# Transformer block with gated recurrence, forgetting attention, cross-attention and squared-ReLU MLP

A Trainium2 kernel in Tile, and a series of changes to it. Each change is traced through the code, then its result is given.

The kernel takes 512 tokens of width 1024 through a gated recurrence and forgetting attention, a cross-attention over `mem`, and an MLP, and normalises the result. Weights before the MLP arrive as panels listed in `specs`: `next_panel` keeps `stream` two panels ahead of use, `load_unit` loads each half of most panels, usually into a `wr` tile, and ScalarE and VectorE split it into `hi` and `lo` parts in the four-slot pools `whp` and `wlp`. TensorE runs in written order and forms most products from three matmuls on these parts into PSUM tiles. Large products use seven block products in place of eight, so some weight operands are sums of blocks, mostly built by GpSimd DMAs with `accum_op=ALU.add`. Dependencies between tile accesses give the semaphore waits, and some DMAs are also held by `keep_in_program_order`.

## The inputs

The reference program's inputs, by name, type and shape:

~~~text
x: float32 [1, 512, 1024]
mem: float32 [1, 256, 1024]
norm_mix_g: float32 [1, 1024]
w_in: float32 [1, 1024, 3592]
fox_f_bias: float32 [1, 8]
hgrn_lb_logits: float32 [2, 512]
hgrn_norm_g: float32 [1, 128]
w_out: float32 [1, 1024, 1024]
norm_x_g: float32 [1, 1024]
norm_mem_g: float32 [1, 1024]
w_xq: float32 [1, 1024, 1024]
w_xkv: float32 [1, 1024, 2048]
w_xo: float32 [1, 1024, 1024]
norm_ff_g: float32 [1, 1024]
w1: float32 [1, 1024, 4096]
w2: float32 [1, 4096, 1024]
final_norm_g: float32 [1024]
~~~

## The kernel

This version passes the check below. Parts that the changes do not touch are left out, as marked.

~~~python
from collections import deque
from contextlib import ExitStack, nullcontext
import concourse.bass as bass
import concourse.tile as tile
from concourse import mybir
from concourse._compat import with_exitstack
from concourse.masks import make_identity
F32 = mybir.dt.float32
R = mybir.dt.float32r
U8 = mybir.dt.uint8
AF = mybir.ActivationFunctionType
ALU = mybir.AluOpType
AX = mybir.AxisListType
P = 128
S = 512
NT = S // P
D = 1024
KC = D // P
M = 256
WT = 256
FH = 8
FD = 64
DFF = 4096
HG = 512
EPS = 1e-6
H1, H2, B0 = 1.0, 1.6, 3.0
GF = 5
WARM, WARM2 = 7, 4
P1, P2, P3, P4, PW = 20, 20, 20, 10, -20
MT, NF = 2, 1
F1, F2, F3, F4, B1 = 1.6, 3.2, 1.5, 1.0, 2.0
FX = (4.4, 4.4, 5.4, 5.4), (3.3, 3.9, 4.5, 5.1)
X1, X2, X3, X4 = 1.5, 2.0, 1.5, 2.0
NEG = -3.0e38
SEVEN = (1, 2, 3, 4, 5, 6, 7)
RAWS, HB, LOADS = 5, 4, 8
COPIES = {12: 2, 19: 1, 20: 0, 24: 1}
PACE = (178.0, 4.7), (301.0, 11.5)
@with_exitstack
def emit(
    ctx: ExitStack,
    tc: tile.TileContext,
    x: bass.AP,
# ... lines 44 to 60 left out
):
# ... lines 62 to 66 left out
    cp = ctx.enter_context(tc.tile_pool(name="cp", bufs=1))
    wrp = ctx.enter_context(tc.tile_pool(name="wrp", bufs=2))
    whp = ctx.enter_context(tc.tile_pool(name="whp", bufs=4))
    wlp = ctx.enter_context(tc.tile_pool(name="wlp", bufs=4))
    ap_ = ctx.enter_context(tc.tile_pool(name="ap", bufs=4))
    s4p = ctx.enter_context(tc.tile_pool(name="s4p", bufs=12))
    k4p = ctx.enter_context(tc.tile_pool(name="k4p", bufs=4))
    q2p = ctx.enter_context(tc.tile_pool(name="q2p", bufs=4))
    t4p = ctx.enter_context(tc.tile_pool(name="t4p", bufs=1))
    t2p = ctx.enter_context(tc.tile_pool(name="t2p", bufs=10))
    s3p = ctx.enter_context(tc.tile_pool(name="s3p", bufs=3))
    smp = ctx.enter_context(tc.tile_pool(name="smp", bufs=16))
    drp = ctx.enter_context(tc.tile_pool(name="drp", bufs=1, space=bass.MemoryType.DRAM))
    mmp = ctx.enter_context(tc.tile_pool(name="mmp", bufs=3, space=bass.MemoryType.PSUM))
    pvp = ctx.enter_context(tc.tile_pool(name="pvp", bufs=1, space=bass.MemoryType.PSUM))
    scp = ctx.enter_context(tc.tile_pool(name="scp", bufs=2, space=bass.MemoryType.PSUM))
    trp = ctx.enter_context(tc.tile_pool(name="trp", bufs=2, space=bass.MemoryType.PSUM))
    def act_tile(name):
        return ap_.tile([P, KC, S], R, tag="act", name=name)
    def s4(shape, name, dt=F32):
        return s4p.tile([P] + shape, dt, tag="s4", name=name)
    def k4(shape, name, dt=F32):
        return k4p.tile([P] + shape, dt, tag="k4", name=name)
    def q2(name):
        return q2p.tile([P, S], R, tag="q2", name=name)
    def t4(name):
        return t4p.tile([P, D], F32, tag="t4", name=name)
    def t2(name, dt=F32, shape=(S,)):
        return t2p.tile([P] + list(shape), dt, tag="t2", name=name)
    def sm(n, name):
        if n > 8:
            return s3p.tile([P, n], F32, tag="s3", name=name, padded_shape=[P, 32])
        return smp.tile([P, n], F32, tag="sm", name=name, padded_shape=[P, 8])
    def mm(name, shape=(S,)):
        return mmp.tile([P] + list(shape), F32, tag="mm", name=name)
    def pvt(name):
        return pvp.tile([P, S], F32, tag="pv", name=name)
    def sc(name, shape=(S,)):
        return scp.tile([P] + list(shape), F32, tag="sc", name=name)
    def tr(name, shape=(S,)):
        return trp.tile([P] + list(shape), F32, tag="tr", name=name)
    def f(a):
        return a.bitcast(F32)
    def panel(w, n0):
        return [(slice(0, WT), w[:, n0 : n0 + WT].rearrange("(k p) n -> p k n", p=P))]
    def wide(w, *n0s):
        n = S // len(n0s)
        return [
            [(slice(i * n, (i + 1) * n), w[k0 * P : (k0 + 4) * P, n0 : n0 + n].rearrange("(k p) n -> p k n", p=P)) for i, n0 in enumerate(n0s)]
            for k0 in (0, 4)
        ]
    specs = []
    for n0 in (2056, 2312, 1544, 1800, 1024):
        specs.append(panel(w_in, n0))
    GORDER = ("1", "5", "6", "3", "7", "2", "4")
    def block0(rc):
        r, c = int(rc[0]), int(rc[1])
        return w_in[r * S : (r + 1) * S, 2568 + c * S : 2568 + (c + 1) * S].rearrange("(k p) n -> p k n", p=P)
    specs += [lambda name=name: product_unit(name) for name in GORDER]
    specs[4].append((slice(WT, WT + FH), w_in[:, 1536:1544].rearrange("(k p) n -> p k n", p=P)))
    def pair(p):
        return [
            (slice(0, P), w_in[:, p * P : (p + 1) * P].rearrange("(k p) n -> p k n", p=P)),
            (slice(P, 2 * P), w_in[:, 512 + p * P : 512 + (p + 1) * P].rearrange("(k p) n -> p k n", p=P)),
        ]
    specs += [pair(0), pair(1), panel(w_in, 1024 + WT), pair(2), *wide(w_xkv, D), pair(3), *wide(w_xkv, D + S)]
    LATE = len(specs)
    for j in range(4):
        specs.append(panel(w_xkv, j * WT))
    for w in (w_out, w_xq, w_xo):
        for j in range(4):
            specs.append(panel(w, j * WT))
    NG = DFF // HG
    stream = []
    state = {"used": 0, "halves": 0}
    copies, copied = deque(), set()
    UW, UK = WT + FH, KC // 2
    def new_parts(shape, name):
        pad = [P, UK * (UW + FH)]
        hi = whp.tile([P, shape[0] * shape[1]], R, tag="wh", name=f"wh{name}", padded_shape=pad)
        lo = wlp.tile([P, shape[0] * shape[1]], R, tag="wl", name=f"wl{name}", padded_shape=pad)
        return [t.rearrange("p (k n) -> p k n", k=shape[0]) for t in (hi, lo)]
    def split_of(hi, lo, raw):
        def split(what="hl"):
            at = None
            if "h" in what:
                at = ac.activation(hi, raw, AF.Copy)
            if "v" in what:
                ve.tensor_copy(hi, raw)
            if "l" in what:
                at_lo = ve.tensor_tensor(lo, raw, f(hi), ALU.subtract)
                return at or at_lo
            return at
        return split
    def load_unit(name, spec, ks, parts=1, between=None):
        nw = max(sl.stop for sl, _ in spec)
        uk = ks.stop - ks.start
        hi, lo = new_parts([uk, nw], name)
        state["halves"] += 1
        if len(stream) >= LATE and state["halves"] % 3 == 0:
            raw_ = t4(f"wr{name}")
        else:
            raw_ = wrp.tile([P, uk * nw], F32, tag="wr", name=f"wr{name}", padded_shape=[P, UK * UW])
        raw_ = raw_.rearrange("p (k n) -> p k n", k=uk)
        nk = uk // parts
        splits = []
        for q in range(parts):
            qs, src_ks = slice(q * nk, (q + 1) * nk), slice(ks.start + q * nk, ks.start + (q + 1) * nk)
            for sl, src in spec:
                dma = nc.sync.dma_start(raw_[:, qs, sl], src[:, src_ks, :])
                if len(stream) == 4:
                    tc.keep_in_program_order(dma)
            if between is not None:
                between(q)
            for _ in range(next((n for at, n in reversed(COPIES.items()) if len(stream) >= at), 0)):
                if copies:
                    tc.keep_in_program_order(copies.popleft()())
            splits.append(split_of(hi[:, qs, :], lo[:, qs, :], raw_[:, qs, :]))
        return (hi, lo), splits
    def load_next(parts=2, between=None):
        i = len(stream)
        if i >= len(specs):
            return []
        if callable(specs[i]):
            return specs[i]()
        units, splits = [], []
        uk = specs[i][0][1].shape[1] // 2
        for n in range(2):
            note = None if between is None else (lambda q, n=n: between(n * parts // 2 + q))
            unit, some = load_unit(f"{i}{'ab'[n]}", specs[i], slice(n * uk, (n + 1) * uk), parts // 2, note)
            units.append(unit)
            splits += some
        stream.append(tuple([u[x] for u in units] for x in range(2)))
        return splits
    raw0, sums7 = {}, []
    def load_block(name, rc, tiles):
        raw0[name] = tiles
        for u, t in enumerate(tiles):
            tc.keep_in_program_order(nc.sync.dma_start(t, block0(rc)[:, 2 * u : 2 * u + 2, :]))
    def early_sum():
        load_block("5", "00", [s4p.tile([P, 2, S], F32, tag="s4", name=f"wrs5{u}") for u in "ab"])
        for u in range(2):
            tc.keep_in_program_order(gp.dma_start(raw0["5"][u], block0("01")[:, 2 * u : 2 * u + 2, :], accum_op=ALU.add))
    def second_sum():
        t = t4("wrs6b").rearrange("p (k n) -> p k n", k=2)
        load_block("6", "11", [s4p.tile([P, 2, S], F32, tag="s4", name="wrs6a"), t])
        for u in range(2):
            tc.keep_in_program_order(gp.dma_start(raw0["6"][u], raw0["5"][u], accum_op=ALU.add, max_dma_last_dim=2048))
    def third_sum():
        for k in range(4):
            tc.keep_in_program_order(gp.dma_start(sums7[k], block0("11")[:, k, :], accum_op=ALU.add))
    def fourth_sum():
        for u in range(2):
            tc.keep_in_program_order(gp.dma_start(raw0["6"][u], block0("10")[:, 2 * u : 2 * u + 2, :], accum_op=ALU.add))
    def product_unit(name):
        parts = [new_parts([2, S], f"{len(stream)}{u}") for u in "ab"]
        stream.append(tuple([u[x] for u in parts] for x in range(2)))
        if name in "13":
            pad = [P, UK * UW]
            tiles = [wrp.tile([P, 2 * S], F32, tag="wr", name=f"wr0{name}{u}", padded_shape=pad) for u in "ab"]
            load_block(name, "00" if name == "1" else "11", [t.rearrange("p (k n) -> p k n", k=2) for t in tiles])
        if name == "1":
            for k in range(4):
                t = q2p.tile([P, S], F32, tag="q2", name=f"wrs7{k}")
                tc.keep_in_program_order(nc.sync.dma_start(t, block0("01")[:, k, :]))
                sums7.append(t)
        jobs = []
        for u in range(2):
            hi, lo = parts[u]
            if name == "7":
                jobs += [split_of(hi[:, k, :], lo[:, k, :], sums7[2 * u + k]) for k in range(2)]
                continue
            raw = raw0[{"2": "5", "4": "6"}.get(name, name)][u]
            jobs.append(split_of(hi, lo, raw))
        if name == "3":
            jobs.append(fourth_sum)
        if name in "24":
            jobs += [lambda: tc.keep_in_program_order(copies.popleft()())] * 4
        if name == "3":
            jobs.append(lambda: load_block("5", "10", raw0["5"]))
        return jobs
    def next_panel():
        while len(stream) < min(state["used"] + 2, len(specs)):
            for split in load_next():
                with ahead(PW):
                    split()
        r = stream[state["used"]]
        state["used"] += 1
        return r
    def chunk(t, k, sl):
        if isinstance(t, list):
            n = KC // len(t)
            return t[k // n][:, k % n, sl]
        return t[:, k, sl]
    def gemm_fm(ps, wt, col, ahi, alo, n=S, order=range(KC), begun=False):
        whi, wlo = wt
        sl = slice(col, col + P)
        for n_, k in enumerate(order):
            hi, lo = chunk(ahi, k, slice(0, n)), chunk(alo, k, slice(0, n))
            wh, wl = chunk(whi, k, sl), chunk(wlo, k, sl)
            te.matmul(ps, wh, hi, start=n_ == 0 and not begun, stop=False)
            te.matmul(ps, wh, lo, start=False, stop=False)
            at = te.matmul(ps, wl, hi, start=False, stop=k == order[-1])
            yield presum.tick(3 * n / 2400, at)
    def gemm_tm(ps, wt, ahi, alo, tb, nk=KC):
        whi, wlo = wt
        sl = slice(tb * P, (tb + 1) * P)
        for k in range(nk):
            hi, lo = chunk(ahi, k, sl), chunk(alo, k, sl)
            n = whi[0].shape[2]
            wh, wl = chunk(whi, k, slice(0, n)), chunk(wlo, k, slice(0, n))
            te.matmul(ps, hi, wh, start=k == 0, stop=False)
            te.matmul(ps, hi, wl, start=False, stop=False)
            at = te.matmul(ps, lo, wh, start=False, stop=k == nk - 1)
            yield presum.tick(3 * n / 2400, at)
    def gemm_wide(pss, ahi, alo, done):
        for half in range(2):
            whi, wlo = next_panel()
            for u in range(2):
                for tb, ps in enumerate(pss):
                    sl = slice(tb * P, (tb + 1) * P)
                    for kk in range(2):
# ... lines 289 to 296 left out
    def ahead(n):
        return tc.high_priority(offset=n) if n else nullcontext()
    class Fill:
        def __init__(self):
            self.q = deque()
            self.credit = 0.0
        def add(self, gen, name=None):
            self.q.append((gen, name))
# ... lines 305 to 311 left out
        def run(self, us):
            self.credit += us
            while self.credit > 0 and self.q:
                self.credit -= self.step()
            if not self.q:
                self.credit = 0.0
        def until(self, name):
            while any(n == name for _, n in self.q):
                self.credit -= self.step()
            self.credit = max(self.credit, 0.0)
    def fill_rest(fl):
        while fl.q:
            yield fl.step()
    fill = Fill()
    def run_now(gen):
        for _ in gen:
            pass
    ctx.enter_context(tc.manual_schedule(engines={mybir.EngineType.PE}))
    ident = cp.tile([P, P], F32, name="ident")
    make_identity(nc, ident)
    xt = ap_.tile([P, NT, D], F32, tag="act", name="xt")
    gmr = t2("gmr", F32, (P,))[0:KC, :]
    ac.dma_start(gmr, norm_mix_g[0].rearrange("(k p) -> k p", p=P))
    def load_x(g, n=WT):
        gs = slice(g, g + n)
        nc.sync.dma_start(xt[:, :, gs], x[:, gs].rearrange("(t p) n -> p t n", p=P))
    def more_x(q):
        if q == 0:
            load_x(P, P)
        if q < 3:
            load_x((q + 1) * WT)
# ... lines 343 to 356 left out
    mhalf = cp.tile([P, 8], F32, name="mhalf")
    ve.memset(mhalf, -0.5)
    ones = cp.tile([P, 1], F32, name="ones")
# ... lines 360 to 376 left out
    mku = cp.tile([P, 2, 6, 32], U8, name="mku")
# ... lines 378 to 388 left out
    id64 = cp.tile([P, 64], F32, name="id64")
    gp.tensor_tensor(id64, ident[:, 0:64], ident[:, 64:128], op=ALU.add)
    tri = cp.tile([P, 2, P], F32, name="tri")
    gp.memset(tri, 1.0)
    gp.affine_select(out=tri[:, 0, :], in_=tri[:, 0, :], compare_op=ALU.is_ge, fill=0.0, base=0, pattern=[[1, P]], channel_multiplier=-1)
    park = ap_.tile([P, KC, S], F32, tag="act", name="park")
    parked = set()
    hn_hi, hn_lo = act_tile("hn_hi"), act_tile("hn_lo")
    xTd = drp.tile([4, P, 2, S], F32, name="xTd")
    SUMS = {"5": ("00", "01"), "7": ("01", "11"), "6": ("11", "5")}
    def block1(g, rc):
        r, c = int(rc[0]), int(rc[1])
        n0 = g * HG + c * WT
        return w1[r * S : (r + 1) * S, n0 : n0 + WT].rearrange("(k p) n -> p k n", p=P)
    def block2(g, rc):
        r, c = int(rc[0]), int(rc[1])
        k0 = g * HG + r * 2 * P
        return w2[k0 : k0 + 2 * P, c * S : (c + 1) * S].rearrange("(k p) n -> p k n", p=P)
    wsum = {}
    def sum_jobs(kind, g):
        block, shape = (block1, [P, UK, WT]) if kind == "u" else (block2, [P, 2, S])
        for name in SUMS:
            wsum[kind, g, name] = drp.tile(shape, F32, name=f"ws{kind}{g}{name}")
        def first(name):
            dma = nc.sync.dma_start(wsum[kind, g, name], block(g, SUMS[name][0]))
            copied.add((kind, g, name))
            return dma
        def sums():
            for name, (_, b) in SUMS.items():
                while (kind, g, name) not in copied:
                    copies.popleft()()
                src = wsum[kind, g, b] if b in SUMS else block(g, b)
                more = {"max_dma_last_dim": 2048} if b in SUMS else {}
                yield gp.dma_start(wsum[kind, g, name], src, accum_op=ALU.add, **more)
        return [lambda name=name: first(name) for name in SUMS], sums()
    class Presum:
        def __init__(self):
            self.jobs, self.spent, self.next, self.at = deque(), 0.0, PACE[0][0], None
        def emit(self):
            while self.jobs:
                dma = next(self.jobs[0], None)
                if dma is None:
                    self.jobs.popleft()
                    continue
                sync = mybir.DependencyInfo(mybir.DependencyClass.Sync, mybir.DependencyReason.DATA)
                tc.add_manual_dep(dma.ins, self.at.ins.name, sync, reason="presum")
                if self.spent >= PACE[-1][0]:
                    tc.keep_in_program_order(dma)
                if len(self.jobs) > 1:
                    self.jobs[0], self.jobs[1] = self.jobs[1], self.jobs[0]
                return dma
        def tick(self, us, at):
            self.spent, self.at = self.spent + us, at
            while self.jobs and self.spent >= self.next:
                gap = next(gap for begin, gap in reversed(PACE) if self.next >= begin)
                if gap is None:
                    self.next = min(begin for begin, _ in PACE if begin > self.next)
                    continue
                self.emit()
                self.next += gap
            return us
    presum = Presum()
    sets = []
    for g in range(DFF // HG):
        if g + 1 in SEVEN:
            sets.append(sum_jobs("u", g + 1))
        sets.append(sum_jobs("d", g))
    for i in range(0, len(sets), 2):
        for some in zip(*(c for c, _ in sets[i : i + 2])):
            copies.extend(some)
    presum.jobs.extend(j for _, j in sets)
    ms0 = sm(NT, "ms0")
    gv = cp.tile([P, 33], F32, name="gv")
    lmx, lden = sm(4, "lmx"), sm(4, "lden")
    le = cp.tile([P, 2, 4], F32, name="le")
    lb, oml = cp.tile([P, 4], F32, name="lb"), cp.tile([P, 4], F32, name="oml")
    xps = {}
    def x_T(c):
        xps[c] = (tr, sc, pvt)[(0, 0, 1, 1, 2, 0, 0, 1)[c]](f"xn{c}")
        for tb in range(NT):
            te.transpose(xps[c][:, tb * P : (tb + 1) * P], xt[:, tb, c * P : (c + 1) * P], ident)
    def x_hi(c):
        ac.activation(hn_hi[:, c, :], xps[c], AF.Identity, scale=g_mix[:, c : c + 1])
    def x_lo(c):
        ve.scalar_tensor_tensor(hn_lo[:, c, :], xps[c], g_mix[:, c : c + 1], f(hn_hi[:, c, :]), op0=ALU.mult, op1=ALU.subtract)
# ... lines 474 to 482 left out
    def x_sq(tb):
        junk = s4([D], f"x0j{tb}")
        if tb < 2:
            ac.activation(junk, xt[:, tb, :], AF.Square, scale=1.0 / 32.0, accum_out=ms0[:, tb : tb + 1])
        else:
            ve.tensor_tensor_reduce(out=junk, in0=xt[:, tb, :], in1=xt[:, tb, :], scale=1.0 / D, scalar=0.0, op0=ALU.mult, op1=ALU.add, accum_out=ms0[:, tb : tb + 1])
    gmp = pvt("gmp")[:, 0:KC]
    te.transpose(gmp, gmr, ident[0:KC, 0:KC])
    g_mix = cp.tile([P, KC], F32, name="g_mix")
    with tc.manual_schedule(engines={mybir.EngineType.Activation, mybir.EngineType.DVE}):
# ... lines 493 to 504 left out
        def first_rows(w, a, start):
            for i in range(2):
                te.matmul(gfps[i], chunk(w, 0, slice(i * P, (i + 1) * P)), a[:, 0, :], start=start, stop=False)
# ... lines 508 to 555 left out
        r0t = cp.tile([P, 2, NT], F32, name="r0")
        r0, r16 = r0t[:, 0, :], r0t[:, 1, :]
        rstd_of(ms0, NT, "r0", r0)
        fb = cp.tile([P, FH], F32, name="fb")
# ... lines 560 to 564 left out
        rbc = cp.tile([P, S], F32, name="rbc")
# ... lines 566 to 570 left out
        for hp in range(2):
            Fg.append(s4([2, S], f"F{hp}"))
            Mv.append(s4([2, S], f"mov{hp}"))
            Sa.append(s4([2, S], f"sta{hp}"))
        def kt_(h):
            return (Sa, Mv)[h % 2][h // 2][:, h % 2, :]
        def qt_(h):
            return (Mv, Sa)[h % 2][h // 2][:, h % 2, :]
        sg = [t2(f"sg{h}") for h in range(4)]
        def gate(h):
            ve.tensor_tensor(sg[h], gfps[h], rbc, ALU.mult)
            ac.activation(sg[h], sg[h], AF.Sigmoid)
        def forget(h):
            F_ = Fg[h // 2][:, h % 2, :]
            ac.activation(F_, sg[h], AF.Identity, scale=oml[:, h : h + 1], bias=lb[:, h : h + 1])
            ac.activation(kt_(h), F_, AF.Identity, scale=-1.0, bias=1.0)
# ... lines 587 to 594 left out
        gate(2)
        for h in range(3):
            forget(h)
    g_x, g_mem, g_ff, g_h = gv[:, 0:8], gv[:, 8:16], gv[:, 16:24], gv[:, 24:25]
    gate(3)
    forget(3)
    mx_hi = act_tile("mx_hi")
    nr0 = sm(NT, "nr0")
    ve.tensor_scalar(nr0, r0, -1.0, None, op0=ALU.mult)
    hsum, hdif = {}, {}
    h1, h2 = slice(0, WT), slice(WT, S)
    def token_sums():
        for c in range(KC):
            ac.activation(park[:, c, :], park[:, c, :], AF.Identity, scale=g_mix[:, c : c + 1])
        A1a, A2a, A1b, A2b = (park[:, ks, h] for ks in (slice(0, 4), slice(4, 8)) for h in (h1, h2))
        for name in "5637":
            hdif[name] = k4([4, WT], f"hd{name}")
        ve.tensor_tensor(hdif["5"], A2b, A2a, ALU.subtract)
        ve.tensor_tensor(hdif["6"], hdif["5"], A1a, ALU.add)
        ve.tensor_tensor(hdif["3"], hdif["6"], A1b, ALU.subtract)
        ve.tensor_tensor(hdif["7"], A1a, A2a, ALU.subtract)
    def token_parts():
        hs = [t.rearrange("p k (h n) -> p (k h) n", h=2) for t in (mx_hi, mx_lo)]
        for i, name in enumerate("5637"):
            hi, lo = hsum[name] = [t[:, 4 * i : 4 * i + 4, :] for t in hs]
            sign = -1.0 if name == "6" else 1.0
            ac.activation(hi, hdif[name], AF.Copy, scale=sign)
            ve.scalar_tensor_tensor(lo, hdif[name], sign, f(hi), op0=ALU.mult, op1=ALU.subtract)
        for name, ks, h in (("1", slice(0, 4), h1), ("2", slice(4, 8), h1), ("4", slice(4, 8), h2)):
            hsum[name] = hn_hi[:, ks, h], hn_lo[:, ks, h]
    for hp in range(2):
        wt = next_panel()
        if hp == 0:
            early_sum()
        if hp == 1:
            second_sum()
            token_sums()
            mx_lo = act_tile("mx_lo")
            token_parts()
        for j in range(2):
            h = 2 * hp + j
            ps = mm(f"gq{h}")
# ... lines 637 to 639 left out
    def proj_tm(dst, n0, func, name):
        wt = next_panel()
        for tp in range(2):
            ps = mm(f"{name}{n0}{tp}", (2, WT))
            for j in range(2):
                yield from gemm_tm(ps[:, j, :], wt, hn_hi, hn_lo, 2 * tp + j)
            for j in range(2):
                tb = 2 * tp + j
                ac.activation(dst(tb, n0), ps[:, j, :], func, scale=r0[:, tb : tb + 1])
    def proj_wide(dsts, func, name):
        pss = [mm(f"{name}{tb}") for tb in range(NT - 1)] + [pvt(f"{name}3")]
        n = S // len(dsts)
        def done(tb, ps):
            for i, dst in enumerate(dsts):
                ac.activation(dst(tb), ps[:, i * n : (i + 1) * n], func, scale=r0[:, tb : tb + 1])
        yield from gemm_wide(pss, hn_hi, hn_lo, done)
    iv = [s4([2, S], f"iv{t}") for t in range(2)]
    gg = []
    fvt = []
    z = sm(32, "z")
    z3 = z.rearrange("p (t h) -> p t h", h=FH)
    def proj_ff():
        wt = next_panel()
        dst = new_fv()
        for tb in range(NT):
            ps = mm(f"gi0{tb}", (WT + FH,))
            yield from gemm_tm(ps, wt, hn_hi, hn_lo, tb)
            ac.activation(dst(tb), ps[:, 0:WT], AF.Identity, scale=r0[:, tb : tb + 1])
            ve.scalar_tensor_tensor(z3[:, tb, :], ps[:, WT : WT + FH], r0[:, tb : tb + 1], fb, op0=ALU.mult, op1=ALU.add)
    def new(lst, name):
        lst.extend((k4 if name == "gg" else s4)([2, S], f"{name}{t}") for t in range(2))
        return
        yield
    def new_fv():
        t = s4([NT, WT], f"fv{len(fvt)}")
        fvt.append(t)
        return lambda tb, n0=0: t[:, tb, :]
    U, W = [], []
    def seven(names):
        def tok(ts, tb):
            return ts[tb // 2][:, tb % 2, :]
# ... lines 681 to 733 left out
    Ft = cp.tile([P, NT, FH], F32, name="Ft")
    Fd = drp.tile([FH, S], F32, name="Fd")
    pre, lf = sm(32, "pre"), sm(32, "lf")
    def gates():
        za = sm(32, "za")
        ac.activation(za, z, AF.Abs)
        ac.activation(za, za, AF.Exp, scale=-1.0)
        ac.activation(za, za, AF.Ln, bias=1.0)
        ve.scalar_tensor_tensor(lf, z, 0.0, za, op0=ALU.min, op1=ALU.subtract)
        ve.tensor_copy(pre[:, 0:8], lf[:, 0:8])
        for tb in range(1, NT - 1):
            b8 = slice(tb * FH, (tb + 1) * FH)
            ve.tensor_tensor(pre[:, b8], pre[:, (tb - 1) * FH : tb * FH], lf[:, b8], ALU.add)
    def gate_sums():
        pF = tr("pF", (32,))
        te.matmul(pF, tri[:, 0, :], lf, start=True, stop=False)
        te.matmul(pF[:, FH:32], tri[:, 1, :], pre[:, 0:24], start=False, stop=True)
        ve.tensor_copy(Ft, pF.rearrange("p (t h) -> p t h", h=FH))
# ... lines 752 to 758 left out
    def halves(a, m):
        return a.rearrange("p (b two m) -> p b two m", two=2, m=m)
    def mixes(m):
        out_ = []
        for hp in range(2):
            mix = t2(f"mix{hp}{m}", F32, (NT, P))
            mv_ = halves(mix.rearrange("p c t -> p (c t)"), m)
            ac.activation(mv_[:, :, 0, :], halves(kt_(2 * hp), m)[:, :, 0, :], AF.Copy)
            ac.activation(mv_[:, :, 1, :], halves(qt_(2 * hp + 1), m)[:, :, 1, :], AF.Copy)
            out_.append(mix)
        return out_
    mixed = mixes(mlev[0])
    for li, m in enumerate(mlev):
        if li == 2:
            third_sum()
        if li == 3:
            fill.until("ff")
            gates()
        if li == 5:
            gate_sums()
        if li == 6:
            gate_rows()
        lvs = []
        for hp in range(2):
            M_ = Mv[hp]
# ... lines 784 to 791 left out
        for hp, ps in enumerate(lvs):
            F_ = Fg[hp]
            if m < 64:
                for j in range(2):
                    ve.copy_predicated(
                        Ac[hp][:, 4 * j : 4 * j + 4].rearrange("p c (b two m) -> p c b two m", two=2, m=m)[:, :, :, 1 - j, :],
                        mku[:, j, li, :].rearrange("p (b m) -> p b m", m=m).unsqueeze(1).to_broadcast([P, NT, w // m, m]),
                        ps[:, :, j, :].rearrange("p c (b m) -> p c b m", m=m),
                    )
            else:
                A_ = s4([8, P], f"A{hp}")
# ... lines 803 to 822 left out
    def keys_behind():
        if 1 in at_k and 1 in at_step:
            order_only = mybir.DependencyInfo(mybir.DependencyClass.NoSync, mybir.DependencyReason.DATA)
            tc.add_manual_dep(at_k[1].ins, at_step[1].ins.name, order_only, reason="first step first")
# ... lines 827 to 865 left out
    def fox_rows(p):
        for h in (2 * p, 2 * p + 1):
            fF[h] = t2(f"nF{h}")
            gp.dma_start(fF[h], Fd[h, :].partition_broadcast(P))
    mt = []
    def load_mem(t):
        m_ = s4([D], f"mt{t}")
        gp.dma_start(m_, mem[t * P : (t + 1) * P, :])
        norm_rows(m_, f"m{t}")
        mt.append(m_)
# ... lines 876 to 878 left out
    def to_mix(c, rec):
        cs = slice(c * P, (c + 1) * P)
        pr = tr(f"pr{c}", (4, P))
        for h in range(4):
            te.transpose(pr[:, h, :], rec[:, h, :], ident)
        ac.activation(mx_hi[:, 4:8, cs], pr, AF.Identity, scale=g_h)
        ve.scalar_tensor_tensor(mx_lo[:, 4:8, cs], pr, g_h, f(mx_hi[:, 4:8, cs]), op0=ALU.mult, op1=ALU.subtract)
# ... lines 886 to 898 left out
    for c in range(NT):
# ... lines 900 to 929 left out
            rec = t2(f"rec{c}", F32, (4, P))
            for h in range(4):
                ve.scalar_tensor_tensor(rec[:, h, :], po[:, h, :], hr[:, h : h + 1], gt[:, h, :], op0=ALU.mult, op1=ALU.mult)
        fill.run(H1)
        if c == NT - 2:
            fill.until("proj0")
        if c == NF:
            fox_rows(0)
        if c == MT:
            load_mem(1)
        if pending is not None:
            to_mix(*pending)
        pending = (c, rec)
        fill.run(H2)
    me, me_hi, me_lo, xvh, xvl, kTh, kTl = [], [], [], [], [], [], []
    def mem_T(c0):
# ... lines 946 to 953 left out
    def mem_v(j):
        if j == 0:
            xvh.extend(s4([D], f"xvh{t}", R) for t in range(2))
            xvl.extend(s4([D], f"xvl{t}", R) for t in range(2))
        js = slice(j * S, (j + 1) * S)
        def done(t, ps):
            ac.activation(xvh[t][:, js], ps, AF.Copy)
            ve.tensor_tensor(xvl[t][:, js], ps, f(xvh[t][:, js]), ALU.subtract)
        yield from gemm_wide([mm(f"xv{j}{t}") for t in range(2)], me_hi, me_lo, done)
    def mem_k(j):
        wt = next_panel()
        kT = k4([2, 2, M], f"kT{j}", R)
        whi, wlo = wt
        for i in range(2):
            ps, sl = mm(f"xk{j}{i}", (2, M)), slice(i * P, (i + 1) * P)
            for k in range(KC):
                both = me[k // 2][:, :, k % 2, :]
                te.matmul(ps, chunk(whi, k, sl), both, start=k == 0, stop=False, skip_group_check=True)
                at = te.matmul(ps[:, 0, :], chunk(wlo, k, sl), both[:, 0, :], start=False, stop=k == KC - 1, skip_group_check=True)
                yield presum.tick(3 * M / 2400, at)
            t = t2(f"xkt{j}{i}", F32, (M,))
            ac.activation(t, ps[:, 1, :], AF.Copy)
# ... lines 976 to 1045 left out
    def fox_biases(n):
        for j in range(2):
            fox_bias((*pairs[n], j))
# ... lines 1049 to 1053 left out
    for n in range(len(pairs) + 2):
        if n < len(pairs):
            p, tb = pairs[n]
            if tb == 0:
# ... lines 1058 to 1064 left out
                elif p == 2:
                    fill.add(mem_v(1))
                    for i in range(4):
                        fill.add(mem_k(i))
        if n >= 3 and n % 2 == 1:
            for step in pairs[n - 3 : n - 1]:
                fox_out(*step)
        if 1 <= n <= len(pairs):
            for j in range(2):
                fox_T((*pairs[n - 1], j))
        if n == 0:
            me.extend(s4([2, 2, M], f"me{t}", R) for t in range(4))
            me_hi.extend(t[:, 0] for t in me)
            me_lo.extend(t[:, 1] for t in me)
        elif n <= KC // 2:
            mem_T(2 * n - 2)
        if n < len(pairs):
            fox_scores(*pairs[n])
            if n + 1 < len(pairs):
                fox_biases(n + 1)
            if tb == 2 and p < 3:
                fox_rows(p + 1)
        fill.run(FX[min(n // NT, 1)][n % NT])
    hT = []
    def load_hT():
        for j in range(4):
            t = s4([2, S], f"hT{j}")
            gp.dma_start(t, xTd[j])
            hT.append(t)
    def hTc(c):
        return hT[c // 2][:, c % 2, :]
    run_now(fill_rest(fill))
    load_hT()
    def residual(src_hi, src_lo, g, dst_hi, dst_lo, name, ssq, order, nlast, after=None, hooks={}, open_end=False):
        ps_, gens = {}, {}
        def open_(c):
            if c % 2 == 0:
                open_.wt = next_panel()
            ps_[c] = mm(f"{name}{c}")
            gens[c] = gemm_fm(ps_[c], open_.wt, (c % 2) * P, src_hi, src_lo, order=order)
        def early():
            for c in range(3):
                open_(c)
                for _ in range(KC - nlast):
                    yield next(gens[c])
        def rest():
            for c in range(KC):
                if c not in gens:
                    open_(c)
                yield from gens[c]
                if open_end and c == KC - 1:
                    last_xw.append(ps_[c])
                    return
                hc = hTc(c)
                ve.tensor_tensor(hc, hc, ps_[c], ALU.add)
                ac.activation(dst_hi[:, c, :], hc, AF.Identity, scale=g[:, c : c + 1])
                ve.scalar_tensor_tensor(dst_lo[:, c, :], hc, g[:, c : c + 1], f(dst_hi[:, c, :]), op0=ALU.mult, op1=ALU.subtract)
                if ssq is None:
                    pass
                elif c == 0:
                    gp.tensor_tensor(ssq, hc, hc, op=ALU.mult)
                else:
                    sq = t2(f"{name}sq{c}")
                    gp.tensor_tensor(sq, hc, hc, op=ALU.mult)
                    gp.tensor_tensor(ssq, ssq, sq, op=ALU.add)
                if after is not None and c in (2, 4, 6):
                    after(c - 2)
                    after(c - 1)
                hooks.get(c, lambda: None)()
        return early, rest
    def mean_sq(ssq, name):
# ... lines 1136 to 1204 left out
    def to_tok(c):
        tok_copy(c, tok_T(c))
    def tok_T(c):
        ps = tr(f"ht{c}")
        for tb in range(NT):
            te.transpose(ps[:, tb * P : (tb + 1) * P], hTc(c)[:, tb * P : (tb + 1) * P], ident)
        return ps
# ... lines 1212 to 1245 left out
    HS = S // 2
    units, raws, copyY, unit_q = {}, {}, {}, deque()
    sqs, comb, hbs = {}, {}, {}
    PRODUCTS = ("1", "5", "6", "2", "7", "3", "4")
    SPLITS = ("1", "6", "5", "2", "7", "3", "4")
    CLOSING = ("1", "5", "6", "2", "3", "7", "4")
    FIRST = ("1", "2", "5", "6", "7", "3", "4")
    QUAD = {"1": "00", "2": "10", "3": "11"}
    raw_n = [0]
    def raw_tile(name):
# ... lines 1256 to 1258 left out
        if raw_n[0] % RAWS in (0, 2):
            return wrp.tile([P, D], F32, tag="wr", name=f"wr{name}", padded_shape=[P, UK * UW])
        return s4([D], f"wr{name}")
    load_q = deque()
    def add_unit(key, shape):
# ... lines 1264 to 1267 left out
        def load():
# ... lines 1269 to 1280 left out
            if (kind, g) == ("u", 1):
                tc.keep_in_program_order(dma)
                order_only = mybir.DependencyInfo(mybir.DependencyClass.NoSync, mybir.DependencyReason.DATA)
                tc.add_manual_dep(dma.ins, first_dma[-1].ins.name, order_only, reason="first group first")
            box.append(raw)
        def prep():
# ... lines 1287 to 1290 left out
            with ahead(0 if late else PW):
                split = split_of(unit[0], unit[1], box[0])()
                if late:
                    order_only = mybir.DependencyInfo(mybir.DependencyClass.NoSync, mybir.DependencyReason.DATA)
                    tc.add_manual_dep(split.ins, copyY[g].ins.name, order_only, reason="copy first")
# ... lines 1296 to 1301 left out
    def add_first(part):
        name = f"u0{part}"
        rc = {"1": "00", "2": "10", "5": "01", "6": "11"}.get(part)
        def load():
# ... lines 1306 to 1310 left out
            if rc[1] == "0":
                raw = wrp.tile([P, D], F32, tag="wr", name=f"wr{name}", padded_shape=[P, UK * UW])
# ... lines 1313 to 1326 left out
    def first_sum(part, a, b):
        t = a if part == "7" else s4([UK, WT], f"wr0{part}")
        tc.keep_in_program_order(ve.tensor_tensor(t, a, b, ALU.add))
        block_sum[part] = t
    def up_units(g):
        for part in SPLITS:
            add_unit(("u", g, part), [UK, WT])
    def down_units(gs):
        for name in CLOSING if gs[-1] == NG - 1 else PRODUCTS:
            for g in gs:
                add_unit(("d", g, name), [2, S])
# ... lines 1338 to 1353 left out
    def square(ps, out_, sign=1.0):
        ac.activation(out_, ps, AF.Relu, scale=sign)
        ac.activation(out_, out_, AF.Square)
    def square_neg(g, q):
        if g == 1:
            ve.scalar_tensor_tensor(q, q, 0.0, q, op0=ALU.min, op1=ALU.mult)
        else:
            square(q, q, -1.0)
# ... lines 1362 to 1408 left out
    def x_scaled(c):
        if c > 5:
            x67[c] = t2(f"xg{c}")
        ac.activation(x67[c] if c > 5 else hTc(c), hTc(c), AF.Identity, scale=g_ff[:, c : c + 1])
    def x_view(c, n, h):
        if c > 5:
            return x67[c][:, h].unsqueeze(1)
        return hT[c // 2][:, c % 2 : c % 2 + n, h]
# ... lines 1417 to 1424 left out
    def x_blocks():
        def part(t, k, h):
            return t[:, k * UK : (k + 1) * UK, h * HS : (h + 1) * HS]
# ... lines 1428 to 1431 left out
        for i, n in enumerate("5637"):
            xsum[n] = tuple(t[:, i * UK : (i + 1) * UK, :] for t in (xs_hi, xs_lo))
    def x_hi_of(n, ks=slice(0, UK)):
        ac.activation(xsum[n][0][:, ks, :], xd[n][:, ks, :], AF.Copy, scale=-1.0 if n == "6" else 1.0)
    def x_parts(n):
        x_hi_of(n)
        x_lo_of(n)
# ... lines 1439 to 1458 left out
    def behind_w4(at, n):
        order_only = mybir.DependencyInfo(mybir.DependencyClass.NoSync, mybir.DependencyReason.DATA)
        tc.add_manual_dep(at.ins, at_w4[n].ins.name, order_only, reason="first group first")
# ... lines 1462 to 1473 left out
    def hidden_ahead(key, n, within=None):
        used = hb_order.index(key)
        for k in hb_order[used : used + n]:
            if k not in hbs and k[0] in comb and (within is None or k[0] in within):
                hidden_part(*k)
    def add_to(ps, rows, half, t, sign):
        a = acc[2 * rows + t][:, half * S : (half + 1) * S]
        if sign > 0:
            return ve.tensor_tensor(a, ps, a, ALU.add)
        return ve.scalar_tensor_tensor(a, ps, -1.0, a, op0=ALU.mult, op1=ALU.add)
    PLAN = {
# ... lines 1485 to 1492 left out
    def mlp_down(gs):
        end = gs[-1] == NG - 1
        banks = {}
        for name in CLOSING if end else PRODUCTS:
# ... lines 1497 to 1501 left out
            for g, t in [(g, t) for t in range(2) for g in gs] if rows_first else [(g, t) for g in gs for t in range(2)]:
# ... lines 1503 to 1523 left out
                for rows, half, sign in goes:
                    at = add_to(ps, rows, half, t, sign)
                    if rows_first and t == 0:
                        order_only = mybir.DependencyInfo(mybir.DependencyClass.NoSync, mybir.DependencyReason.DATA)
                        tc.add_manual_dep(at.ins, at_lo[0].ins.name, order_only, reason="last low half first")
# ... lines 1529 to 1534 left out
    def last_product(gs, banks):
        name = CLOSING[-1]
        def steps(g, t, cols):
            (whi, wlo), hb = unit("d", g, name), hbs[g, name]
            for k in range(2):
                hi, lo = (hb[:, x, k, t * P : (t + 1) * P] for x in range(2))
                yield from ((hi, whi[:, k, cols]), (hi, wlo[:, k, cols]), (lo, whi[:, k, cols]))
        def product(ps, t, cols, start):
            ops = [op for g in gs for op in steps(g, t, cols)]
            for i, (a, b) in enumerate(ops):
                te.matmul(ps, a, b, start=start and i == 0, stop=i == len(ops) - 1, skip_group_check=True)
        with tc.manual_schedule(engines={mybir.EngineType.Activation, mybir.EngineType.DVE}):
# ... lines 1547 to 1551 left out
            for tb, (half, o, r_) in enumerate(deferred):
# ... lines 1553 to 1555 left out
                tc.add_manual_dep(at.ins, at_u0[0].ins.name, order_only, reason="product 4 first")
# ... lines 1557 to 1578 left out
    def squares(a, o, v0, name):
        v = sm(1, name)
        ve.tensor_tensor_reduce(out=o, in0=a, in1=a, scale=1.0 / D, scalar=v0, op0=ALU.mult, op1=ALU.add, accum_out=v)
        return v
    def row_scale(r, v):
        gp.tensor_tensor(r, v, mhalf[:, 0:1], op=ALU.pow)
        return r
    def rows_(tb):
        return slice(tb * P, (tb + 1) * P)
    def scale_a(tb, o, r):
        _, cs, ag = fin[tb]
        ac.activation(o[:, cs], ag, AF.Identity, scale=r)
    def dma_a(queue, tb, o):
        cs = fin[tb][1]
        queue.dma_start(out[rows_(tb), cs], o[:, cs])
    def scale_b(tb, half, o, r, src=None):
        cs = slice(half * S, (half + 1) * S)
        src = acc[tb][:, cs] if src is None else src
        return ve.scalar_tensor_tensor(o[:, cs], src, r, gfin[half], op0=ALU.mult, op1=ALU.mult)
    FINAL = (("2", 0), ("7", 1), ("3", 0))
# ... lines 1599 to 1631 left out
    def at5():
        split_first("1")
        split_first("2")
        first_sum("5", blk["00"], blk["01"])
        first_sum("6", block_sum["5"], blk["11"])
        block_sum["4"] = block_sum["6"]
# ... lines 1638 to 1646 left out
    gfin = [q2p.tile([P, S], F32, tag="q2", name=f"gfin{i}") for i in range(2)]
# ... lines 1648 to 1694 left out
    e2 = cp.tile([P, NT], F32, name="e2")
    eps3 = cp.tile([P, NT], F32, name="eps3")
# ... lines 1697 to 1727 left out
_INS = ['x', 'mem', 'norm_mix_g', 'w_in', 'fox_f_bias', 'hgrn_lb_logits', 'hgrn_norm_g', 'w_out', 'norm_x_g', 'norm_mem_g', 'w_xq', 'w_xkv', 'w_xo', 'norm_ff_g', 'w1', 'w2', 'final_norm_g']
_OUTS = [((1, 512, 1024), 'float32')]
def kernel(**inputs):
# ... lines 1731 to 1737 left out
    for name in _INS:
        a = _np.ascontiguousarray(inputs[name])
        arrays[f"in_{name}_dram"] = a
        args.append(nc.dram_tensor(f"in_{name}_dram", a.shape, _mybir.dt.from_np(a.dtype), kind="ExternalInput").ap())
    for i, (shape, dtype) in enumerate(_OUTS):
        dt = _mybir.dt.from_np(_np.dtype(dtype))
        args.append(nc.dram_tensor(f"out_{i}_dram", shape, dt, kind="ExternalOutput").ap())
# ... lines 1745 to 1750 left out
~~~

## The check

Each version is built for the chip and then run in the instruction-level simulator with its race detector on. The run must end, and the outputs must be finite and agree with the reference within bounds. A version can fail by a data race (a PSUM bank conflict among them), a semaphore race, a deadlock, NaN or inf, wrong values, a read of memory that it has not written, or a refusal by the build. The simulator fills memory that was never written with NaN and refuses most reads of bytes that still belong to an earlier tile. Tile gives a tile its slot at its first write; tiles of one tag take their slots in the order in which the code first writes them, while other ready work may be reordered; a deadlock over slots is found when the kernel is built.

## Change 1, to the kernel above

This one passes the check and is taken as given; a later change starts from it.

~~~diff
--- before.py
+++ after.py
@@ -27,14 +27,14 @@
 GF = 5
 WARM, WARM2 = 7, 4
 P1, P2, P3, P4, PW = 20, 20, 20, 10, -20
-MT, NF = 2, 1
-F1, F2, F3, F4, B1 = 1.6, 3.2, 1.5, 1.0, 2.0
+MT, NF = 3, 2
+F1, F2, F3, F4, B1 = 1.6, 2.7, 1.5, 1.0, 2.0
 FX = (4.4, 4.4, 5.4, 5.4), (3.3, 3.9, 4.5, 5.1)
 X1, X2, X3, X4 = 1.5, 2.0, 1.5, 2.0
 NEG = -3.0e38
 SEVEN = (1, 2, 3, 4, 5, 6, 7)
 RAWS, HB, LOADS = 5, 4, 8
-COPIES = {12: 2, 19: 1, 20: 0, 24: 1}
+COPIES = {2: 2, 4: 0, 10: 2, 19: 1, 20: 0, 24: 1}
 PACE = (178.0, 4.7), (301.0, 11.5)
 @with_exitstack
 def emit(
@@ -118,11 +118,14 @@
     specs = []
     for n0 in (2056, 2312, 1544, 1800, 1024):
         specs.append(panel(w_in, n0))
+    GSUMS = {"5": ("00", "01"), "7": ("01", "11"), "6": ("11", "5"), "4": ("10", "6")}
     GORDER = ("1", "5", "6", "3", "7", "2", "4")
     def block0(rc):
         r, c = int(rc[0]), int(rc[1])
         return w_in[r * S : (r + 1) * S, 2568 + c * S : 2568 + (c + 1) * S].rearrange("(k p) n -> p k n", p=P)
-    specs += [lambda name=name: product_unit(name) for name in GORDER]
+    gsum = {name: drp.tile([P, 4, S], F32, name=f"wsg{name}") for name in GSUMS}
+    for name in GORDER:
+        specs.append([(slice(0, S), gsum[name] if name in GSUMS else block0({"1": "00", "2": "10", "3": "11"}[name]))])
     specs[4].append((slice(WT, WT + FH), w_in[:, 1536:1544].rearrange("(k p) n -> p k n", p=P)))
     def pair(p):
         return [
@@ -173,9 +176,7 @@
         for q in range(parts):
             qs, src_ks = slice(q * nk, (q + 1) * nk), slice(ks.start + q * nk, ks.start + (q + 1) * nk)
             for sl, src in spec:
-                dma = nc.sync.dma_start(raw_[:, qs, sl], src[:, src_ks, :])
-                if len(stream) == 4:
-                    tc.keep_in_program_order(dma)
+                nc.sync.dma_start(raw_[:, qs, sl], src[:, src_ks, :])
             if between is not None:
                 between(q)
             for _ in range(next((n for at, n in reversed(COPIES.items()) if len(stream) >= at), 0)):
@@ -187,8 +188,6 @@
         i = len(stream)
         if i >= len(specs):
             return []
-        if callable(specs[i]):
-            return specs[i]()
         units, splits = [], []
         uk = specs[i][0][1].shape[1] // 2
         for n in range(2):
@@ -449,6 +448,14 @@
             return us
     presum = Presum()
     sets = []
+    for name, (a, _) in GSUMS.items():
+        for ks in (slice(0, 2), slice(2, 4)):
+            copies.append(lambda name=name, a=a, ks=ks: nc.sync.dma_start(gsum[name][:, ks, :], block0(a)[:, ks, :]))
+    def gate_sums_w():
+        for name, (_, b) in GSUMS.items():
+            for ks in (slice(0, 2), slice(2, 4)):
+                src, more = (gsum[b][:, ks, :], {"max_dma_last_dim": 2048}) if b in GSUMS else (block0(b)[:, ks, :], {})
+                tc.keep_in_program_order(gp.dma_start(gsum[name][:, ks, :], src, accum_op=ALU.add, **more))
     for g in range(DFF // HG):
         if g + 1 in SEVEN:
             sets.append(sum_jobs("u", g + 1))
@@ -625,9 +632,9 @@
     for hp in range(2):
         wt = next_panel()
         if hp == 0:
-            early_sum()
+            assert len(copied) == 0 and len(stream) > 3
+            gate_sums_w()
         if hp == 1:
-            second_sum()
             token_sums()
             mx_lo = act_tile("mx_lo")
             token_parts()
@@ -769,8 +776,6 @@
         return out_
     mixed = mixes(mlev[0])
     for li, m in enumerate(mlev):
-        if li == 2:
-            third_sum()
         if li == 3:
             fill.until("ff")
             gates()
@@ -933,10 +938,10 @@
         fill.run(H1)
         if c == NT - 2:
             fill.until("proj0")
+        if c == MT:
+            load_mem(1)
         if c == NF:
             fox_rows(0)
-        if c == MT:
-            load_mem(1)
         if pending is not None:
             to_mix(*pending)
         pending = (c, rec)
~~~

## Change 2, on top of change 1

This one passes the check and is taken as given; some later changes start from it.

~~~diff
--- before.py
+++ after.py
@@ -197,53 +197,6 @@
             splits += some
         stream.append(tuple([u[x] for u in units] for x in range(2)))
         return splits
-    raw0, sums7 = {}, []
-    def load_block(name, rc, tiles):
-        raw0[name] = tiles
-        for u, t in enumerate(tiles):
-            tc.keep_in_program_order(nc.sync.dma_start(t, block0(rc)[:, 2 * u : 2 * u + 2, :]))
-    def early_sum():
-        load_block("5", "00", [s4p.tile([P, 2, S], F32, tag="s4", name=f"wrs5{u}") for u in "ab"])
-        for u in range(2):
-            tc.keep_in_program_order(gp.dma_start(raw0["5"][u], block0("01")[:, 2 * u : 2 * u + 2, :], accum_op=ALU.add))
-    def second_sum():
-        t = t4("wrs6b").rearrange("p (k n) -> p k n", k=2)
-        load_block("6", "11", [s4p.tile([P, 2, S], F32, tag="s4", name="wrs6a"), t])
-        for u in range(2):
-            tc.keep_in_program_order(gp.dma_start(raw0["6"][u], raw0["5"][u], accum_op=ALU.add, max_dma_last_dim=2048))
-    def third_sum():
-        for k in range(4):
-            tc.keep_in_program_order(gp.dma_start(sums7[k], block0("11")[:, k, :], accum_op=ALU.add))
-    def fourth_sum():
-        for u in range(2):
-            tc.keep_in_program_order(gp.dma_start(raw0["6"][u], block0("10")[:, 2 * u : 2 * u + 2, :], accum_op=ALU.add))
-    def product_unit(name):
-        parts = [new_parts([2, S], f"{len(stream)}{u}") for u in "ab"]
-        stream.append(tuple([u[x] for u in parts] for x in range(2)))
-        if name in "13":
-            pad = [P, UK * UW]
-            tiles = [wrp.tile([P, 2 * S], F32, tag="wr", name=f"wr0{name}{u}", padded_shape=pad) for u in "ab"]
-            load_block(name, "00" if name == "1" else "11", [t.rearrange("p (k n) -> p k n", k=2) for t in tiles])
-        if name == "1":
-            for k in range(4):
-                t = q2p.tile([P, S], F32, tag="q2", name=f"wrs7{k}")
-                tc.keep_in_program_order(nc.sync.dma_start(t, block0("01")[:, k, :]))
-                sums7.append(t)
-        jobs = []
-        for u in range(2):
-            hi, lo = parts[u]
-            if name == "7":
-                jobs += [split_of(hi[:, k, :], lo[:, k, :], sums7[2 * u + k]) for k in range(2)]
-                continue
-            raw = raw0[{"2": "5", "4": "6"}.get(name, name)][u]
-            jobs.append(split_of(hi, lo, raw))
-        if name == "3":
-            jobs.append(fourth_sum)
-        if name in "24":
-            jobs += [lambda: tc.keep_in_program_order(copies.popleft()())] * 4
-        if name == "3":
-            jobs.append(lambda: load_block("5", "10", raw0["5"]))
-        return jobs
     def next_panel():
         while len(stream) < min(state["used"] + 2, len(specs)):
             for split in load_next():
~~~

## Change 3, on top of change 2

~~~diff
--- before.py
+++ after.py
@@ -558,6 +558,7 @@
     g_x, g_mem, g_ff, g_h = gv[:, 0:8], gv[:, 8:16], gv[:, 16:24], gv[:, 24:25]
     gate(3)
     forget(3)
+    gate_sums_w()
     mx_hi = act_tile("mx_hi")
     nr0 = sm(NT, "nr0")
     ve.tensor_scalar(nr0, r0, -1.0, None, op0=ALU.mult)
~~~

The change adds a call of `gate_sums_w` after `forget(3)`, ahead of the loop over `hp` that also calls it. Two things are to be checked: whether each block named second in `GSUMS` is added into its `gsum` tile exactly once before that tile is loaded, and whether all eight `gsum` copies have been taken from `copies` before the first accumulation is traced.

`gate_sums_w` adds the second block of every `GSUMS` entry each time it is called, and nothing in it records an earlier call. It is now traced after `forget(3)` and again at `hp == 0`. The additions `block0("01")` into "5" and `block0("11")` into "7" are thus issued twice, which alone spoils those sums.

The copies stand in the order "5", "7", "6", "4", two halves each. Entry `2: 2` pops two per `load_unit`, so four per panel: `specs[2]` releases those of "5" and "7", and `specs[3]` those of "6" and "4". `next_panel` loads to `state["used"] + 2`. After `forget(3)` two panels are used, so `stream` holds three; `specs[3]` comes only with the call at the top of the `hp` loop.

The added call therefore finds "5" and "7" written and "6" not. Its third entry accumulates `gsum["5"]` onto `gsum["6"][:, 0:2, :]`; an accumulating DMA reads its destination, here the simulator's NaN fill. That read comes before any doubled sum can reach the output.

Verdict: it produces NaN or inf.

Result: the version produced NaN or inf.

~~~text
NonfiniteError: wsg6_107 has 131072 nan elements, 100%
~~~

## Change 4, to the kernel above

~~~diff
--- before.py
+++ after.py
@@ -173,9 +173,7 @@
         for q in range(parts):
             qs, src_ks = slice(q * nk, (q + 1) * nk), slice(ks.start + q * nk, ks.start + (q + 1) * nk)
             for sl, src in spec:
-                dma = nc.sync.dma_start(raw_[:, qs, sl], src[:, src_ks, :])
-                if len(stream) == 4:
-                    tc.keep_in_program_order(dma)
+                nc.sync.dma_start(raw_[:, qs, sl], src[:, src_ks, :])
             if between is not None:
                 between(q)
             for _ in range(next((n for at, n in reversed(COPIES.items()) if len(stream) >= at), 0)):
~~~

The change stops pinning to program order the `nc.sync` loads that `load_unit` issues when `len(stream) == 4`. Two things are to be checked: whether the `wr` slots can still be granted in code order alongside the pinned `load_block` DMAs without a circular wait, and whether each split of that unit still waits for both DMAs that fill its `raw_` tile.

`wrp` has two slots. The halves of `specs[4]` take the slots that the halves of `specs[3]` free, and the two `wr` tiles of product "1" come next in that order. The tiles of `specs[3]` are freed by its splits, which need only their own loads and the `wh` and `wl` slots left by the panel two before. Those in turn are freed by matmuls, and none of these steps reads `raw0` or another tile filled by `load_block`. So the pinned DMAs of "1" can wait for the splits of `specs[4]`, but no slot or data of those loads depends on a `load_block` DMA. The diff only removes ordering edges, and the tag order stays, so no circle forms.

Each half of `specs[4]` has two DMAs, into columns 0 to 255 and 256 to 263 of `raw_`. Its split receives `raw_[:, qs, :]`, all 264 columns, in both the ScalarE and the VectorE step. The accesses overlap both writes, so each split waits for both completion semaphores. The Trainium skill's DMA page makes the full count, and not issue order, the proof that data has landed.

Verdict: it passes the check.

Result: the version passed the check.

## Change 5, on top of change 2

~~~diff
--- before.py
+++ after.py
@@ -34,7 +34,7 @@
 NEG = -3.0e38
 SEVEN = (1, 2, 3, 4, 5, 6, 7)
 RAWS, HB, LOADS = 5, 4, 8
-COPIES = {2: 2, 4: 0, 10: 2, 19: 1, 20: 0, 24: 1}
+COPIES = {12: 2, 19: 1, 20: 0, 24: 1}
 PACE = (178.0, 4.7), (301.0, 11.5)
 @with_exitstack
 def emit(
~~~

The change restores `COPIES` to `{12: 2, 19: 1, 20: 0, 24: 1}`, dropping the entries for stream lengths 2, 4 and 10. Two things are to be checked: whether the eight `gsum` copies are popped from `copies` before `gate_sums_w` accumulates into those tiles, and whether each `gsum` tile holds its complete sum when `load_unit` loads it.

`load_unit` scans `reversed(COPIES.items())` for an entry with `len(stream) >= at`, and the smallest key is now 12. While `specs[0]` to `specs[11]` load, the scan falls to the default 0 and nothing is popped. At `hp == 0` `next_panel` has brought `stream` to 4, and the eight `gsum` lambdas still stand at the head of `copies`. The assertion does not notice: `copied` is filled only by `first`, so its length is 0, and 4 exceeds 3.

`gate_sums_w()` then traces its first DMA, adding `block0("01")` onto `gsum["5"][:, 0:2, :]`. The Trainium skill's DMA page states that an accumulate reads its destination and writes it later. No write of that tile has been traced, so the read takes the simulator's NaN fill.

For the second place, the `gsum` panels are indices 6, 7, 9 and 11, all loaded before the first pop at length 12. They would load unfinished sums as well, but the first accumulation comes earlier.

Verdict: it produces NaN or inf.

Result: the version produced NaN or inf.

~~~text
NonfiniteError: wsg5_105 has 131072 nan elements, 100%
~~~
